# A change to a kernel

A Trainium2 kernel in raw Bass. Each change is traced through the code before it is run; then its result is given, and at the end why.

## The inputs

From the reference program:

~~~python
D_MODEL = 1024
BATCH = 1
SEQ = 1024
DEPTH = 1
GLA_HEADS = 4
GLA_DV = D_MODEL // GLA_HEADS
GLA_DK = GLA_DV // 2
GLA_RANK = 16
GLA_TAU = 16.0
GLA_CHUNK = 64
SWA_HD = 64
SWA_HEADS = D_MODEL // SWA_HD
SWA_KV_HEADS = 2
SWA_WINDOW = 128
ROPE_DIM = SWA_HD // 4
ROPE_THETA = 500000.0
D_FF = 2816
CONV_W = 3
N_BRANCH = 2
LN_EPS = 1e-5
RMS_EPS = 1e-6
ALPHA = (2.0 * DEPTH) ** 0.25
BETA = (8.0 * DEPTH) ** -0.25
N_MOD = 6
SPLITS = (
    GLA_HEADS * GLA_DK,
    GLA_HEADS * GLA_DK,
    GLA_HEADS * GLA_DV,
    GLA_HEADS * GLA_DV,
    GLA_RANK,
    SWA_HEADS * SWA_HD,
    SWA_KV_HEADS * SWA_HD,
    SWA_KV_HEADS * SWA_HD,
    N_BRANCH * D_MODEL,
)
D_IN = sum(SPLITS)
SPLIT_POINTS = tuple(int(v) for v in np.cumsum(SPLITS)[:-1])
_first_inputs = first_inputs
_narrow_inputs = first_inputs
DEPTH_2 = 2
GRID_W = 64
CTX_LEN = 256
N_EVEN = (DEPTH_2 + 1) // 2
N_ODD = DEPTH_2 // 2
NORM_EPS = 1e-6
ROPE_BASE = 10000.0
RET_HEADS = 8
RET_HD = 64
RWKV_HEADS = 8
def setup_inputs(seed=0):
    out = dict(first_inputs(seed))
    for name, value in second_inputs(seed + 1).items():
        if name != "x":
            out[name + "_2"] = value
    return out
def setup_inputs(seed=0):
    import zlib
    import numpy as np
    out = dict(_drawn_inputs(seed))
    spreads = {}
    factors = {}
    for name, (base, spread) in spreads.items():
        noise = np.random.default_rng([zlib.crc32(name.encode()), seed]).standard_normal(out[name].shape)
        drawn = base * np.exp(spread * noise) if base else spread * noise
        out[name] = __import__('jax').numpy.asarray(drawn.astype(out[name].dtype))
    for name, factor in factors.items():
        out[name] = (out[name] * factor).astype(out[name].dtype)
    return out
~~~

## The kernel

This version passes the check below. Parts that the changes do not touch are left out, as marked.

~~~python
import math
from collections import namedtuple
from contextlib import ExitStack, contextmanager
import numpy as np
import concourse.bass as bass
from concourse import mybir
F32 = mybir.dt.float32
I32 = mybir.dt.int32
U32 = mybir.dt.uint32
F32R = mybir.dt.float32r
ALU = mybir.AluOpType
ACT = mybir.ActivationFunctionType
# ... lines 13 to 16 left out
SEQ = 1024
NT = SEQ // P
# ... lines 19 to 25 left out
DMA = 16
# ... lines 27 to 32 left out
def stage(nc, name, *signals):
    sems = {s: nc.alloc_semaphore(f"{name}_{s}") for s in signals}
    reset_spent(nc)
    with ExitStack() as mem:
        def sb(label, shape, dt=F32):
            return mem.enter_context(nc.sbuf_tensor(f"{name}_{label}", shape, dt))
        def ps(label, shape=(P, 512), dt=F32):
            return mem.enter_context(nc.psum_tensor(f"{name}_{label}", list(shape), dt))
        with nc.Block(no_gpsimd_drain=True) as block:
            yield block, namedtuple("Signals", signals)(**sems), sb, ps
    SPENT.extend(sems.values())
# ... lines 44 to 54 left out
def gemm_units(s, sb, ps, hi, lo, w, strips, plan, slots=12, pad=0):
# ... lines 56 to 60 left out
    acc = [ps(f"g_acc{i}") for i in range(2)]
# ... lines 62 to 65 left out
    first = [min(u for u in range(units) if plan[u].strip == st) for st in range(len(strips))] + [units]
# ... lines 67 to 101 left out
        wd, bank, tt = strips[st][1], acc[u % 2], slice(tok, tok + P)
# ... lines 103 to 147 left out
def late_tiles(s, sb, ident, late, cols, hi, lo, pt, steps, affine=None, rows_in=None, norm="rms"):
# ... lines 149 to 254 left out
GH, GDK, GDV, CH = 4, 128, 256, 64
# ... lines 256 to 258 left out
def project_stage(nc, name, ident, parts, w, tiles, kinds, hi=None, lo=None, gates=None, alpha=1.0, affine=None, norm="rms", final=None, late=None):
    n = len(tiles)
    whole = n - 1 if late else n
# ... lines 262 to 266 left out
    with stage(nc, name, "const", "cols", "w0", "w1", "w2", "w3", "w_hi", "w_lo", "x_even", "x_odd", "z_even", "z_odd", "silu", "gated", "turned", "y_hi", "y_lo", "mm", "r_out", "res_even", "res_odd", "var", "std", "normed", "root", "xn", "back", "h", "h_hi", "h_lo", "kept_even", "kept_odd") as (block, s, sb, ps):
# ... lines 268 to 287 left out
        acc = [[ps(f"acc{i}{j}") for j in range(2)] for i in range(2)]
        pb = [ps(f"pb{i}") for i in range(2)]
# ... lines 290 to 447 left out
        def _(dve):
# ... lines 449 to 478 left out
            def step(what, t):
# ... lines 480 to 534 left out
                if what == "lo" and hi is not None:
                    dve.wait_ge(s.h_hi, t + 1)
                    dve.tensor_tensor(lo[:, :, rows(tiles[t].row)], h[:], hi[:, :, rows(tiles[t].row)], ALU.subtract).then_inc(s.h_lo, 1)
# ... lines 538 to 546 left out
def gla_stage(nc, ident, P1, w_lr, b_lr, norm_g, t_prefix, t_suffix, t_causal, YB, Y1):
# ... lines 548 to 555 left out
    with stage(nc, "gla", "const", "init", "lr_in", "w_in", "x0", "x1", "x2", "ga_even", "ga_odd", "gb_even", "gb_odd", "lrT", "lrT_c", "z",
# ... lines 557 to 582 left out
        S = sb("S", [P, 3, GH, GDV])
        sq = sb("sq", [P, GDV])
# ... lines 585 to 588 left out
        bank = [ps(f"b{n}") for n in range(8)]
# ... lines 590 to 594 left out
            def part(what, t):
                if what != "load":
                    return
                if t >= 3:
                    sp.wait_ge(s.kv, 2 * (t - 3) + 2)
                    sp.wait_ge(s.gated, t - 2)
                sp.dma_start(x_all[:, t % 3], P1[t * P:(t + 1) * P, 0:C_LR]).then_inc((s.x0, s.x1, s.x2)[t % 3], DMA)
# ... lines 602 to 613 left out
        def _(pool):
# ... lines 615 to 621 left out
            def part(what, t):
                par = t % 2
                if what == "out":
                    pool.wait_ge(s.added, t + 1)
                    pool.dma_start(Y1[t * P:(t + 1) * P, :], y[:, par].rearrange("p h v -> p (h v)")).then_inc((s.stored_even, s.stored_odd)[par], DMA)
                    if t + 2 < NT:
                        load(t + 2)
# ... lines 629 to 631 left out
            pool.wait_ge(s.stored_even, NT // 2 * DMA)
            pool.wait_ge(s.stored_odd, NT // 2 * DMA)
# ... lines 634 to 704 left out
        def _(act):
            def part(what, t):
# ... lines 707 to 731 left out
                if what == "square":
# ... lines 733 to 738 left out
                    act.sem_inc(s.sq, 1)
# ... lines 740 to 750 left out
            halves = [za[:, n * NT // 2:(n + 1) * NT // 2] for n in range(2)]
# ... lines 752 to 758 left out
        def _(dve):
            scale = float(GDK) ** -0.5
            def part(what, t):
                x, par = x_all[:, t % 3], t % 2
                if what == "dmid":
# ... lines 764 to 767 left out
                    dve.tensor_tensor(dmid[:], cum, mid[:].broadcast_to([P, 2 * GH, CH]), ALU.subtract).then_inc(s.dmid, 1)
# ... lines 769 to 807 left out
                if what == "var":
                    dve.wait_ge(s.sq, t + 1)
                    dve.tensor_scalar(ss[:], ss[:], 1.0 / GDV, 1e-6, ALU.mult, ALU.add).then_inc(s.var, 1)
                if what == "y":
# ... lines 812 to 814 left out
                    if t >= 2:
                        dve.wait_ge((s.stored_even, s.stored_odd)[par], t // 2 * DMA)
# ... lines 817 to 830 left out
            for t in range(NT):
                dve.wait_ge(s.ln, 2 * t // NT + 1)
                dve.scalar_tensor_tensor(g[:, t], bank[t][:], 0.0, za[:, t], ALU.min, ALU.subtract).then_inc(s.g, 1)
            in_order(part)
SH, SHD, SKV = 16, 64, 2
NEG = -1.0e30
ROPE_F = 8
TWO_PI = 2.0 * math.pi
PI_1 = 6.28125
PI_2 = float(np.float32(TWO_PI - PI_1))
PI_3 = float(np.float32(TWO_PI - PI_1 - float(np.float32(TWO_PI - PI_1))))
ROUND = 12582912.0
PI_LIM = 3.1415925
def swa_tables():
    q, k = np.arange(P)[:, None], np.arange(P)[None, :]
    prev = np.where(k > q, 0.0, NEG)
    cur = np.where(k <= q, 0.0, NEG)
    mask = np.concatenate([prev, cur], 1).astype(np.float32)
# ... lines 849 to 854 stand in the diff
    dve.tensor_scalar(turns, turns, ROUND, None, ALU.add)
    dve.drain()
    dve.tensor_scalar(turns, turns, ROUND, None, ALU.subtract)
    dve.drain()
    dve.scalar_tensor_tensor(out, turns, -PI_1, ang, ALU.mult, ALU.add)
    dve.drain()
    dve.scalar_tensor_tensor(out, turns, -PI_2, out, ALU.mult, ALU.add)
    dve.drain()
    dve.scalar_tensor_tensor(out, turns, -PI_3, out, ALU.mult, ALU.add)
    dve.drain()
    if quarter:
        dve.tensor_scalar(out, out, quarter * TWO_PI, None, ALU.add)
        dve.drain()
    dve.tensor_scalar(out, out, PI_LIM, -PI_LIM, ALU.min, ALU.max)
    dve.drain()
# ... lines 870 to 881 left out
def in_stage(nc, ident, t_eye, padded, src, w_first, b_first, w_in, P1, pos, sinks, t_mask, t_first, t_freq, YB, conds, mods):
    with stage(nc, "g_in", "id_in", "zero", "pad_out", "c_in", "c_silu", "f0", "f1", "f2", "f3", "f4", "f5", "f6", "f7", "bias_T", "row_mm", "rows", "cond", "silu", "rows_in", "cols_T", "cols", "in0", "in1", "in2", "var", "std", "xn", "in_T", "h", "h_hi", "h_lo",
               "m_even", "m_odd", "mb0", "mb1", "mb2", "mb3", "m_acc", "m_mm", "m_res", "m_out_even", "m_out_odd", "const", "init", "arg", "table", "x_even", "x_odd", "roped", "turned", "qkT", "scores", "s_free",
               "neg_max", "probs", "p_turned", "p_copied", "pv", "y", "stored", *G_SIGNALS) as (block, s, sb, ps):
        G = 4
        with nc.sbuf_tensor("g_in_first", [P, KC, 2 * D], F32) as first_w:
# ... lines 888 to 896 left out
        ang = sb("ang", [P, NT, ROPE_F])
        turns = sb("turns", [P, NT, ROPE_F])
        arg = sb("arg", [P, 2, NT, 1, ROPE_F])
# ... lines 900 to 931 left out
        po = ps("po", [P, 2 * G, SHD])
# ... lines 933 to 1039 left out
        def _(pe):
# ... lines 1041 to 1095 left out
            def turn(t):
# ... lines 1097 to 1356 left out
def ffn_up_stage(nc, ident, hi, lo, left, cols, X1, cv, w_up, conv_w, conv_b, fT):
    with stage(nc, "up", "taps_in", "taps_T", "taps", "w_in", "hi_done", "lo_done", "mm", "act_c", "conv", "gelu", "ps_free", "w_a", "w_b", "w_c", "w_d", "first_hi", "first_lo", *LATE_SIGNALS) as (block, s, sb, ps):
# ... lines 1359 to 1363 left out
        acc = [[ps(f"acc{i}{j}", [P, SEQ]) for j in range(2)] for i in range(2)]
# ... lines 1365 to 1394 left out
        def _(pe):
# ... lines 1396 to 1402 left out
            def whole(par):
# ... lines 1404 to 1499 left out
def down_stage(nc, ident, fT, raw, cols, w, x_in, ctx, X2, gate, affine, kinds, hi, lo):
    blocks = len(PASSES) * FC
    after = blocks + 2
# ... lines 1503 to 1528 left out
    with stage(nc, "down", "const", "cols", "raw_even", "raw_odd", "f_hi", "w_hi", "f_lo", "w_lo", "mm", "evac", "x_even", "x_odd", "var", "std",
# ... lines 1530 to 1541 left out
        acc = [[ps(f"acc{i}{j}") for j in range(2)] for i in range(3)]
# ... lines 1543 to 1654 left out
        def _(dve):
# ... lines 1656 to 1698 left out
            def piece(what, n):
                line, xt = lines[n], x(n)
                first = line.acc is not None
# ... lines 1702 to 1746 left out
def even_stage(nc, ident, hi, lo, rest, cols, X2, affine, w_in, U2, U2q, mu, w0, w2, a0, a2, kk_w, ka, rk_w, PC, PD):
# ... lines 1748 to 1750 left out
    with stage(nc, "g_even", "mu_in", "rows", "q_done", "q_out0", "q_out1", "q_out2", "q_out3", "rows_in", "const", "late_const", "x_even", "x_odd", "near", "mixed", "keyed", "root", "tanh", "turned", "tT",
# ... lines 1752 to 1754 left out
        with ExitStack() as early:
            first = lambda label, shape: early.enter_context(nc.sbuf_tensor(f"g_even_{label}", shape, F32))
# ... lines 1757 to 1780 left out
        sq = ring[0][:].rearrange("p (h d) -> p h d", d=HD)
# ... lines 1782 to 1826 left out
            def part(what, t):
                if what == "fetch" and t == 0:
                    load_near(0)
                    load_x(0)
                if what == "fetch_x" and t == 0:
                    shift_stored(sp, 1)
                    load_x(1)
                if what == "rv":
                    tile = slice(t * P, (t + 1) * P)
                    sp.wait_ge(s.mixed, t + 1)
                    sp.dma_start(PC[tile, 0:512], x[:, t % 2, 0:512]).then_inc(rv_out[t % 2], DMA)
                    sp.dma_start(PC[tile, 512:1024], x[:, t % 2, 1024:1536]).then_inc(rv_out[t % 2], DMA)
                    if t + 1 < NTA:
                        load_near(t + 1)
                if what == "result" and t + 2 < NTA:
                    load_x(t + 2)
# ... lines 1843 to 1869 left out
            def part(what, t):
                tile = slice(t * P, (t + 1) * P)
                if what == "okk_out":
                    pool.wait_ge(s.okk, t + 1)
                    pool.dma_start(PC[tile, 1024:1536], okk[:]).then_inc(s.okk_kept, DMA)
                if what == "result":
                    pool.wait_ge(s.scaled_out, t + 1)
                    pool.wait_ge(s.od_done, t + 1)
                    pool.dma_start(PD[:, tile, :].rearrange("d p n -> p d n"), od[:].rearrange("p d a n -> p d (a n)")).then_inc(s.od_kept, DMA)
                if what == "sums":
                    pool.wait_ge(s.k_done, t + 1)
                    pool.dma_start(PC[tile, 1536:], dots[:]).then_inc(s.dots_kept, DMA)
# ... lines 1882 to 1896 left out
            def part(what, t):
                if what == "turn":
                    pe.wait_ge(s.tanh, t + 1)
                    if t:
                        pe.wait_ge(s.freed, 4 * t)
                    for n in range(2):
                        op = pe.transpose(pT[:, n, :], td[:, n, :], ident[:])
                    op.then_inc(s.turned, 1)
                if what == "lora":
                    if t == 0:
                        pe.wait_ge(s.const, 8 * DMA)
                    pe.wait_ge(s.tT, t + 1)
                    pe.wait_ge(s.root, t + 1)
                    for n, d in ((0, 0), (0, 1), (1, 0), (1, 1)):
                        half = slice(d * 64, (d + 1) * 64)
                        pe.matmul(ring[2 * n + d][:], tT[half, n, :], lw[half, n, :], start=True, stop=True).then_inc(s.ring, 1)
# ... lines 1913 to 2044 left out
def retention_tables():
# ... lines 2046 to 2048 left out
    ang = np.concatenate([(t // 64).astype(np.float32)[:, None] * inv, (t % 64).astype(np.float32)[:, None] * inv], -1).astype(np.float32)
# ... lines 2050 to 2058 left out
def retention_stage(nc, ident, U2, decay, t_rope, t_dist, t_qpos, t_kpos, YB2, t_feats, w1, b1, f1, w2h, b2, f2, HID):
    FIRST = (("turn", 1), ("copy", 1), ("kd", 1), ("kv", 1), ("keep", 1), ("rotate", 2), ("dist", 0), ("am", 0), ("score", 1), ("silu", 1), ("forward", 0), ("load", 5))
    SECOND = (("backward", 2), ("place", 2), ("qd", 2), ("out", 1), ("square", 0), ("var", 0), ("root", 0), ("y", 0), ("store", 0))
    def in_order(part):
        for t in range(-1, NTA):
# ... lines 2064 to 2067 left out
                elif 0 <= t + later < NTA and (what != "rotate" or t + later >= NTC):
                    part(what, t + later)
            if t == -1:
# ... lines 2071 to 2087 stand in the diff
        am = sb("am", [P, NTA, 2, 4, P])
        qT = sb("qT", [P, NTA, 4, P])
        kT = sb("kT", [P, 2, 4, P])
# ... lines 2091 to 2093 left out
        qd = sb("qd", [P, 2, 2, 4, P])
# ... lines 2095 to 2109 left out
        sq = sb("sq", [P, HN, HD])
        ss = sb("ss", [P, HN])
        rs = sb("rs", [P, HN, 1])
        y = sb("y", [P, 2, HN, HD])
        feats = sb("feats", [33, SEQ])
        w1s = sb("w1s", [33, 64])
        w2s = sb("w2s", [64, 64])
        f_cols = sb("f_cols", [64, 4])
# ... lines 2118 to 2123 stand in the diff
        pa = [ps(f"pa{i}", [P, 4, P]) for i in range(2)]
        po = [ps(f"po{i}", [P, 4, P]) for i in range(2)] + [pk]
        qk_in = (s.qk0, s.qk1, s.qk2, s.qk3)
        v_in = (s.v0, s.v1, s.v2, s.v3, s.v4)
        @block.sync
        def _(sp):
            def part(what, t):
                if what == "load":
                    if t >= 4:
                        sp.wait_ge(s.turned, t - 3)
                        sp.wait_ge(s.k_dec, t - 3)
                    sp.dma_start(qk[:, t % 4], U2[t * P:(t + 1) * P, 0:1024]).then_inc(qk_in[t % 4], DMA)
                if what == "out" and t == 0:
                    sp.wait_ge(s.sine, 8)
                    sp.dma_start(HID, hid).then_inc(s.hid_kept, DMA)
                if what == "store":
                    u = BWD_ORDER[t]
                    sp.wait_ge(s.y, t + 1)
                    sp.dma_start(YB2[u * P:(u + 1) * P, 0:512], y[:, t % 2].rearrange("p h d -> p (h d)")).then_inc((s.stored_even, s.stored_odd)[t % 2], DMA)
# ... lines 2143 to 2154 left out
            sp.wait_ge(s.stored_even, NTA // 2 * DMA)
            sp.wait_ge(s.stored_odd, NTA // 2 * DMA)
            sp.wait_ge(s.hid_kept, DMA)
        @block.gpsimd
        def _(pool):
# ... lines 2160 to 2164 left out
            def part(what, t):
                if what == "forward" and t == 0:
                    pool.wait_ge(s.qk, 2)
                    pool.dma_start(z[:], U2[:, U_RZ:U_WZ].rearrange("(t p) n -> p t n", p=P)).then_inc(s.z_in, DMA)
                if what == "forward" and t:
                    pool.wait_ge(s.kv_out, t + 1)
# ... lines 2171 to 2176 stand in the diff
                        pool.wait_ge(s.y_done, t - 1)
                    for a in range(2):
                        e = slice(a * HD, (a + 1) * HD)
                        if u:
                            pool.tensor_copy(st[e, par, 0, :, e], kv[e, u - 1, 0])
                        if t:
                            pool.tensor_copy(st[e, par, 1, :, e], kv[e, BWD_ORDER[t - 1], 1])
                    pool.drain()
                    pool.sem_inc(s.state, 1)
            pool.dma_start(feats[:], t_feats).then_inc(s.f_const, DMA)
            pool.dma_start(w1s[:], w1).then_inc(s.f_const, DMA)
            pool.dma_start(w2s[:], w2h).then_inc(s.f_const, DMA)
            for n, v in enumerate((b1, f1, b2, f2)):
                pool.dma_start(f_cols[:, n:n + 1], v.rearrange("(p a) -> p a", a=1), allow_slow_non_contiguous=True).then_inc(s.f_const, DMA)
# ... lines 2191 to 2196 left out
        def _(pe):
            def part(what, t):
# ... lines 2199 to 2217 left out
                if what == "score":
                    pe.wait_ge(s.qk, t + 1)
                    if t:
                        pe.wait_ge(s.am, t)
                    for h in range(HN):
# ... lines 2223 to 2237 stand in the diff
                    pe.wait_ge(s.state, t + 1)
                    if t == 0:
                        pe.wait_ge(s.am, NTA)
# ... lines 2241 to 2243 left out
                    for b in range(4):
                        for d in sides:
                            pe.matmul(po[t % 3][:, b, :], qd[:, par, d, b, :], st[:, par, d, b, :], start=d == sides[0], stop=False)
                        for a in range(2):
                            op = pe.matmul(po[t % 3][:, b, a * HD:(a + 1) * HD], am[:, u, a, b, :], v[:, u, (2 * b + a) * HD:(2 * b + a + 1) * HD], start=False, stop=a == 1)
# ... lines 2249 to 2251 left out
        def _(act):
            def part(what, t):
                if what == "copy":
# ... lines 2255 to 2258 left out
                    act.activation(kT[:, t % 2], pk[:], ACT.Copy).then_inc(s.qk, 1)
                if what == "keep":
                    act.wait_ge(s.kv, t + 1)
                    for d in range(2):
                        for a in range(2):
                            e = slice(a * HD, (a + 1) * HD)
# ... lines 2265 to 2274 left out
                if what == "q_exp":
                    for d in range(2):
                        for b in range(4):
# ... lines 2278 to 2284 stand in the diff
                if what == "silu" and t == NTA - 1:
                    act.wait_ge(s.z_in, DMA)
                    for n in range(NTA // 2):
                        op = act.activation(z[:, 2 * n:2 * n + 2], z[:, 2 * n:2 * n + 2], ACT.Silu)
                    op.then_inc(s.silu, 1)
                if what == "square":
                    act.wait_ge(s.y_done, t + 1)
                    if t:
                        act.wait_ge(s.y, t)
                    for h in range(HN):
                        act.activation(sq[:, h], po[t % 3][:, h // 2, h % 2 * HD:(h % 2 + 1) * HD], ACT.Square, accum_out=ss[:, h:h + 1])
                    act.drain()
                    act.sem_inc(s.sq, 1)
                if what == "root":
                    act.wait_ge(s.var, t + 1)
                    act.activation(rs[:, :, 0], ss[:], ACT.Sqrt).then_inc(s.std, 1)
            act.wait_ge(s.const, 2 * DMA)
            for a in range(2):
                e = slice(a * HD, (a + 1) * HD)
# ... lines 2304 to 2311 left out
        def _(dve):
            def part(what, t):
                if what == "rotate":
# ... lines 2315 to 2320 left out
                    for n, (u, w) in enumerate(((a, cos), (b, sin), (a, sin), (b, cos))):
                        dve.tensor_tensor(tmp[:, n], u, w, ALU.mult)
                    dve.drain()
                    dve.tensor_tensor(a, tmp[:, 0], tmp[:, 1], ALU.subtract)
# ... lines 2325 to 2327 left out
                if what == "kd":
                    dve.wait_ge(qk_in[t % 4], (t // 4 + 1) * DMA)
                    if t >= 2:
                        dve.wait_ge(s.kv, t - 1)
                    keys = qk[:, t % 4, 512:1024].rearrange("p (h d) -> p h d", d=HD)
# ... lines 2333 to 2350 stand in the diff
                        m = dist[:, 2 * d + 1:2 * d + 2, :].broadcast_to([P, HN, P])
                        dve.scalar_tensor_tensor(dtmp[:, d], dtmp[:, d], HD ** -0.5, m, ALU.mult, ALU.mult)
                    dve.drain()
# ... lines 2354 to 2361 left out
                if what == "qd":
# ... lines 2363 to 2368 left out
                    for d in range(2):
                        op = dve.tensor_tensor(qd[:, par, d], qT[:, u], qdec[:, d], ALU.mult)
                    op.then_inc(s.q_dec, 1)
                if what == "var":
                    dve.wait_ge(s.sq, t + 1)
                    dve.tensor_scalar(ss[:], ss[:], 1.0 / HD, 1e-6, ALU.mult, ALU.add).then_inc(s.var, 1)
                if what == "y":
                    u, par = BWD_ORDER[t], t % 2
                    dve.wait_ge(s.std, t + 1)
                    dve.reciprocal(rs[:], rs[:])
                    dve.drain()
                    if t == 0:
                        dve.wait_ge(s.silu, 1)
                    if t >= 2:
                        dve.wait_ge((s.stored_even, s.stored_odd)[par], t // 2 * DMA)
                    dve.tensor_tensor(y[:, par], po[t % 3][:].rearrange("p b (a d) -> p (b a) d", a=2), rs[:].broadcast_to([P, HN, HD]), ALU.mult)
                    dve.drain()
                    dve.tensor_tensor(y[:, par], y[:, par], z[:, u].rearrange("p (h d) -> p h d", d=HD), ALU.mult).then_inc(s.y, 1)
                    dve.drain()
# ... lines 2388 to 2399 left out
def hyena_filter_stage(nc, HID, t_decay, w3, t_fwd, KS):
    BLOCKS = 4
    K2 = NT // 2
    def order():
        yield "table", (0, 0)
        yield "pair", 0
        yield "split", (0, 0)
# ... lines 2407 to 2435 stand in the diff
        so = sb("so", [P, 2, 2, HYW])
        with nc.sbuf_tensor("hy_w3s", [P, 2 * SEQ], F32) as w3s:
            pass
        zt = sb("zt", [P, 4, HYW])
        w3p = sb("w3p", [P, 2 * SEQ])
        rows_ = sb("rows", [P, NT, P], F32R)
        m_hi = sb("m_hi", [P, 2 * SEQ], F32R)
        m_lo = sb("m_lo", [64, 2 * SEQ], F32R)
        dec = sb("dec", [P, K2, 2, HYW])
        zh = sb("zh", [P, 2, NT, HYW], F32R)
        zl = sb("zl", [P, 2, NT, HYW], F32R)
        w = sb("w", [P, 2, NT, P])
        th = sb("th", [P, 2, FCH, NT, P], F32R)
        tl = sb("tl", [P, 2, FCH, NT, P], F32R)
# ... lines 2450 to 2452 left out
        acc = [[ps(f"acc{n}{r}") for r in range(2)] for n in range(2)]
        halves = (slice(0, 64), slice(64, P))
# ... lines 2455 to 2457 left out
        def _(sp):
            def load_w(i):
                n, c = divmod(i, FCH)
                if i >= 2:
# ... lines 2462 to 2470 stand in the diff
            load_w(1)
            sp.dma_start(dec[:, 1:], by_row[:, 1:]).then_inc(s.dec_in, DMA)
            for i in range(2, 2 * FCH):
                load_w(i)
# ... lines 2475 to 2481 stand in the diff
                    pool.tensor_tensor(zl[:, b % 2, k], zsrc, zh[:, b % 2, k], ALU.subtract).then_inc(s.z_lo, 1)
                if what == "out":
                    b, c = at
                    n = b % 2
                    pool.wait_ge(s.s_out, FCH * b + c + 1)
                    pool.dma_start(KS[b // 2, c * P:(c + 1) * P, n * 2 * HYW:(n + 1) * 2 * HYW], so[:, c % 2].rearrange("p a c -> p (a c)")).then_inc((s.ks_even, s.ks_odd)[c % 2], DMA)
            in_order(part)
            for n in range(2):
                pool.wait_ge((s.ks_even, s.ks_odd)[n], BLOCKS * FCH // 2 * DMA)
        @block.tensor
        def _(pe):
            def rows_of(b, k):
                i, r, k2 = call(b, k), k // K2, k % K2
                cols = slice(b * HYW, (b + 1) * HYW)
                if i >= 4:
                    pe.wait_ge(s.scaled, i - 3)
                pe.matmul(fil[i % 4][:], rows_[:, 2 * k2 + r, :], m_hi[:, cols], start=True, stop=False)
                pe.matmul(fil[i % 4][:], rows_[halves[0], 2 * k2 + r, :], m_lo[:, cols], start=False, stop=True).then_inc(s.w3_mm, 1)
            def part(what, at):
                if what == "pair":
                    if at == 0:
                        pe.wait_ge(s.hid_lo, 1)
                        pe.wait_ge(s.w3_lo, 1)
                    for n in range(2):
                        rows_of(2 * at + n, 0)
                if what == "chunk":
                    rows_of(*at)
# ... lines 2509 to 2515 stand in the diff
                    for r in range(2):
                        for k2 in range(K2):
                            k = r * K2 + k2
                            pe.matmul(acc[u % 2][r][:], th[:, n, c, k, :], zh[:, b % 2, k], start=k2 == 0, stop=False)
                            pe.matmul(acc[u % 2][r][:], th[:, n, c, k, :], zl[:, b % 2, k], start=False, stop=False)
                            op = pe.matmul(acc[u % 2][r][:], tl[:, n, c, k, :], zh[:, b % 2, k], start=False, stop=k2 == K2 - 1)
                    op.then_inc(s.s_mm, 1)
            in_order(part)
        @block.scalar
        def _(act):
            def part(what, at):
                if what == "table":
                    n, c = at
                    i = FCH * n + c
                    act.wait_ge((s.w_even, s.w_odd)[i % 2], (i // 2 + 1) * DMA)
                    act.activation(th[:, n, c], w[:, i % 2], ACT.Copy).then_inc(s.t_hi, 1)
                if what == "split":
                    b, k = at
                    if k == 0:
                        act.wait_ge(s.first, b // 2 + 1)
                    else:
                        act.wait_ge(s.scaled, call(b, k) + 1)
                    if b >= 2:
                        act.wait_ge(s.s_mm, FCH * (b - 1))
                    zsrc = zt[:, b % 2] if k == 0 else zt[:, 2 + (7 * b + k - 1) % 2]
                    act.activation(zh[:, b % 2, k], zsrc, ACT.Copy).then_inc(s.z_hi, 1)
                if what == "out":
                    u = FCH * at[0] + at[1]
                    act.wait_ge(s.s_mm, u + 1)
                    if u >= 2:
                        act.wait_ge(s.s_out, u - 1)
                    act.activation(odd[:, u % 2], acc[u % 2][1][:], ACT.Copy).then_inc(s.odd_out, 1)
            act.wait_ge(s.hid_in, 2 * DMA)
            act.activation(flat_tile(hid_hi, halves[1]), by_tile(hid, halves[1]), ACT.Copy).then_inc(s.hid_hi, 1)
            act.activation(flat_tile(rows_, halves[0]), by_tile(hid, halves[0]), ACT.Copy).then_inc(s.hid_hi, 1)
            act.wait_ge(s.paired, 1)
            act.activation(m_hi[:], w3p[:], ACT.Copy).then_inc(s.w3_hi, 1)
            in_order(part)
        @block.vector
        def _(dve):
            def scale(b, k, to):
                r, k2 = k // K2, k % K2
                if k2 == 0 and r == 0 and b == 0:
                    dve.wait_ge(s.dec_first, DMA)
                if k == 1 and b == 0:
                    dve.wait_ge(s.dec_in, DMA)
                dve.wait_ge(s.w3_mm, call(b, k) + 1)
                dve.tensor_tensor(zt[:, to], fil[call(b, k) % 4][:], dec[:, k2, r], ALU.mult).then_inc(s.scaled, 1)
# ... lines 2564 to 2570 stand in the diff
                    dve.tensor_tensor(mean[:], zt[0:1, 0], zt[0:1, 1], ALU.add)
                    dve.drain()
                    for n in range(2):
                        dve.tensor_scalar(zt[0:1, n], mean[:], 0.5, None, ALU.mult)
                    dve.drain()
                    dve.sem_inc(s.first, 1)
                if what == "chunk":
                    b, k = at
# ... lines 2579 to 2586 stand in the diff
                    dve.wait_ge(s.t_hi, i + 1)
                    dve.tensor_tensor(tl[:, n, c], w[:, i % 2], th[:, n, c], ALU.subtract).then_inc(s.t_lo, 1)
                if what == "out":
                    u = FCH * at[0] + at[1]
                    dve.wait_ge(s.odd_out, u + 1)
                    if u >= 2:
                        dve.wait_ge((s.ks_even, s.ks_odd)[u % 2], u // 2 * DMA)
                    if u == 0:
                        dve.wait_ge(s.hid_lo, 1)
                    dve.tensor_tensor(so[:, u % 2, 0], acc[u % 2][0][:], odd[:, u % 2], ALU.add)
                    dve.tensor_tensor(so[:, u % 2, 1], acc[u % 2][0][:], odd[:, u % 2], ALU.subtract)
                    dve.drain()
                    dve.sem_inc(s.s_out, 1)
            dve.wait_ge(s.w3_in, 2 * DMA)
            for o in range(2):
                ahead, back = (w3s[:, (2 * o + n) * HYW:(2 * o + n + 1) * HYW] for n in range(2))
# ... lines 2603 to 2605 left out
            dve.sem_inc(s.paired, 1)
            dve.wait_ge(s.hid_hi, 2)
            dve.tensor_tensor(flat_tile(rows_, halves[1]), by_tile(hid, halves[1]), flat_tile(hid_hi, halves[1]), ALU.subtract).then_inc(s.hid_lo, 1)
            dve.wait_ge(s.w3_hi, 1)
            dve.tensor_tensor(m_lo[:], w3p[halves[0]], m_hi[halves[0]], ALU.subtract).then_inc(s.w3_lo, 1)
# ... lines 2611 to 2623 left out
        before = (j < t) if d == 0 else (j > t)
# ... lines 2625 to 2637 left out
def rwkv_stage(nc, ident, PC, PD, t_sums, t_ends, t_pairs, t_level, t_eye16, AD, TD, RW, U2, ln_w, ln_b, YB2):
# ... lines 2639 to 2642 left out
    halves = [slice(0, HD), slice(HD, P)]
# ... lines 2644 to 2670 left out
        for at in range(-3, UNITS):
# ... lines 2672 to 2679 left out
        for what, n in FINAL:
# ... lines 2681 to 2690 left out
    with stage(nc, "rwkv", "summing", "const", "init", "in_f", "in_b", "v_f", "v_b", "gsum", "before", "exps", "gain", "ew", "turned0", "turned1", "turned_out", "cleared", "amat", "a_out", "mc",
# ... lines 2692 to 2717 left out
        T = sb("T", [P, HN, HD])
# ... lines 2719 to 2833 left out
            def part(what, n, i, d):
                if what == "gain" and n >= 2:
                    pool.wait_ge(s.exps, 2 * n + 2)
                    wait(pool, s.mc, n - 3)
                    pool.tensor_tensor(gain[:, n % 4], ecol[:, (n - 2) % 4, :, 0], ecol[:, n % 4, :, 1], ALU.mult)
                    pool.drain()
                    pool.sem_inc(s.gain, 1)
                if what == "out_out":
                    pool.wait_ge(s.o_out, n + 1)
                    pool.dma_start(RW[d, tokens(i, d), :], O[:]).then_inc((s.stored_f, s.stored_b)[d], DMA)
                if what == "y_bonus":
                    pool.wait_ge(s.y_const, 2 * DMA)
                    if n >= K8:
                        pool.wait_ge(own_z[n], 3 * DMA)
                    else:
                        pool.wait_ge(s.y_in_z, (n + 1) * (3 * DMA))
                    pool.tensor_tensor(v_in(n), v_in(n), ydots[:, d].broadcast_to([P, HN, HD]), ALU.mult)
                    pool.drain()
                    vf = v_in(n).rearrange("p h d -> p (h d)")
                    pool.tensor_tensor(vf, vf, yw[:, 1], ALU.add)
                    pool.drain()
                    pool.sem_inc(s.y_bonus, 1)
                if what == "y_end":
                    pool.wait_ge(s.y_done, n + 1)
                    pool.dma_start(YB2[i * P:(i + 1) * P, 512:1024], yx[:, d]).then_inc((s.y_stored_even, s.y_stored_odd)[d], DMA)
# ... lines 2859 to 2864 left out
        def _(pe):
            pe.wait_ge(s.summing, 2 * DMA)
            def part(what, n, i, d):
# ... lines 2868 to 2878 left out
                if what in ("turn0", "turn1"):
                    first, turned = (0, s.turned0) if what == "turn0" else (2, s.turned1)
# ... lines 2881 to 3167 left out
HYW = 512
NFREQ = SEQ
HALF = NFREQ // 2
FCH = HALF // P
GRID_C, GRID_R = 64, 16
WIN_R, WIN_C = 8, 16
def hyena_tables():
# ... lines 3175 to 3177 left out
    ang = (np.float32(2.0 * math.pi / SEQ) * np.arange(SEQ, dtype=np.float32)[:, None] * bands[None]).astype(np.float32)
    feats = np.concatenate([t, np.cos(ang), -np.sin(ang)], -1).astype(np.float32).T.copy()
# ... lines 3180 to 3182 left out
    both = np.stack([np.cos(th), np.sin(th)], 1).astype(np.float32)
    both = both.reshape(NT // 2, P, 2, 2, FCH, P)
# ... lines 3185 to 3188 left out
    before, behind = np.ones((P, NT), np.float32), np.ones((P, NT), np.float32)
    before[0, 0] = 0.0
# ... lines 3191 to 3195 left out
def odd_stage(nc, ident, hi, lo, left, cols, H1, w_in, U3, U3p, KV3, cw, cb, t_edges, VX, rpb, t_hot, BIAS):
# ... lines 3197 to 3200 left out
    with stage(nc, "g_odd", "const", "x_in", "own", "sides", "y_done", "stored", "tab_in", "init", "tab_T", "tab", "hot_even", "hot_odd", "b_mm", "b_out", "b_stored",
# ... lines 3202 to 3217 left out
        pb = ps("pb")
# ... lines 3219 to 3374 left out
def hyena_na_stage(nc, ident, t_fwdb, t_inv, VX, KS, hy_bias, ZO, U3, KV3, BIAS, NA):
# ... lines 3376 to 3400 left out
    with stage(nc, "mix", "z_in", "z_hi", "z_lo", "w_0", "w_1", "w_2", "w_3", "conv_mm", "t_hi", "t_lo", "odd_out", "read", "ks_even", "ks_odd", "ks_read", "prod", "mixed", "b_row", "zb", "g_even", "g_odd",
               "y_done", "z_even", "z_odd", "kq_in", "kq_T", "kq", "v_in", "b_in", "s_mm", "neg_max", "probs", "p_turned", "p_out", "pv", "y", "stored") as (block, s, sb, ps):
        zh = sb("zh", [P, 2, NT // 2, HYW], F32R)
        zl = sb("zl", [P, 2, NT // 2, HYW], F32R)
# ... lines 3405 to 3411 left out
        first = sb("first", [P, 2, 2, 2, HYW])
# ... lines 3413 to 3432 left out
        acc = [ps(f"acc{i}") for i in range(3)]
# ... lines 3434 to 3577 left out
        def _(pe):
# ... lines 3579 to 3620 left out
            def convolve(c):
                b = block_at(c)
                if b.f is not None:
# ... lines 3624 to 3636 left out
                    t_hi, t_lo = (v[:, c % 2].rearrange("p (k q) -> p k q", q=P) for v in (th, tl))
# ... lines 3638 to 3677 left out
        def _(act):
            def scaled(dst, src, j):
# ... lines 3680 to 3855 left out
def tables():
    prefix, suffix, causal = gla_tables()
    mask, first, freq = swa_tables()
    rope, dist, q_pos, k_pos = retention_tables()
    sums, ends, pairs, level, eye16 = rwkv_tables()
    feats, decay, fwd, inv, fwdb = hyena_tables()
# ... lines 3862 to 3869 left out
def split_pair(nc, name, tokens):
    with nc.sbuf_tensor(f"{name}_hi", [P, KC, tokens], F32R) as hi, nc.sbuf_tensor(f"{name}_lo", [P, KC, tokens], F32R) as lo:
        yield hi, lo
def program(nc, T):
# ... lines 3874 to 3898 left out
    with nc.sbuf_tensor("ident", [P, P], F32) as ident:
# ... lines 3900 to 3911 left out
        with split_pair(nc, "h3", ALL) as (hi, lo):
          with nc.sbuf_tensor("rest", [P, 2, 4, 256], F32) as rest, nc.sbuf_tensor("mod_cols", [P, 2, 3, KC], F32) as cols:
# ... lines 3914 to 3933 left out
def kernel(**inputs):
# ... lines 3935 to 3938 left out
    for name, a in list(inputs.items()) + list(tables().items()):
        a = np.ascontiguousarray(a)
        arrays[f"in_{name}"] = a
        T[name] = nc.dram_tensor(f"in_{name}", a.shape, mybir.dt.from_np(a.dtype), kind="ExternalInput").ap()
    T["out"] = nc.dram_tensor("out_y", (1, SEQ, D), F32, kind="ExternalOutput").ap()
# ... lines 3944 to 3946 left out
~~~

## The check

Each version is built for the chip and then run in the instruction-level simulator with its race detector on. The run must end, and the outputs must be finite and agree with the reference within bounds. A version can fail by a data race, a semaphore race, a deadlock, NaN or inf, wrong values, a read of memory that it has not written, or a refusal by the build. The simulator fills memory that was never written with NaN and refuses most reads of bytes that still belong to an earlier tile. The race detector takes semaphore waits and drains, with what follows from them, as order. Queue order serves between TensorE's matmuls and transposes, except in the row-tile case below; on another engine it does not order a compute instruction's write after an earlier compute instruction's read, whatever the distance. It also counts as data races, when nothing orders them, two engines on one PSUM bank and 32-partition quadrant, reads included; two matmuls from different row tiles of one tiling mode into one bank and quadrant; and two Pool instructions in which different Q7 cores both read or both write the same 16 partitions, the cores being counted from each operand's start partition. A wait on an engine's compute instruction covers its earlier compute instructions. Most reads of SBUF or PSUM bytes last written under another tensor's name are refused, padding included.

## Change 1, to the kernel above

~~~diff
--- before.py
+++ after.py
@@ -849,6 +849,22 @@
     first = np.concatenate([np.full((P, P), NEG), cur], 1).astype(np.float32)
     freq = (500000.0 ** (-(np.arange(0, 16, 2, dtype=np.float32) / 16))).astype(np.float32)
     return mask, first, np.tile(freq, NT)[None, :]
+def pool_reduced(pool, out, ang, turns):
+    pool.tensor_scalar(turns, ang, 1.0 / TWO_PI, None, ALU.mult)
+    pool.drain()
+    pool.tensor_scalar(turns, turns, ROUND, None, ALU.add)
+    pool.drain()
+    pool.tensor_scalar(turns, turns, ROUND, None, ALU.subtract)
+    pool.drain()
+    for n, turn in enumerate((PI_1, PI_2, PI_3)):
+        pool.tensor_scalar(out, turns, -turn, None, ALU.mult)
+        pool.drain()
+        pool.tensor_tensor(ang, ang, out, ALU.add)
+        pool.drain()
+    pool.tensor_scalar(ang, ang, PI_LIM, None, ALU.min)
+    pool.drain()
+    pool.tensor_scalar(out, ang, -PI_LIM, None, ALU.max)
+    pool.drain()
 def reduced_sine(dve, out, ang, turns, quarter):
     dve.tensor_scalar(turns, ang, 1.0 / TWO_PI, quarter, ALU.mult, ALU.add)
     dve.drain()
@@ -2071,17 +2087,21 @@
                 part("dist_exp", 0)
             if t == 4:
                 part("q_exp", 0)
-            if t in (0, 4):
-                part("hid_mm", t // 4)
+            if 0 <= t - 2 < 8:
+                part("sine", t - 2)
+            if t == -1:
+                part("net", 0)
+            if 0 <= t - 3 < 4:
+                part("net", t - 2)
             if 0 <= t < 8:
-                part("hid", t)
+                part("angle", t)
         for n in range(-2, NTA):
             for what, later in SECOND:
                 if 0 <= n + later < NTA:
                     part(what, n + later)
     with stage(nc, "ret", "const", "pos_in", "rope", "z_in", "exps", "dec", "kdec", "gch", "dmat", "q_exp", "qk0", "qk1", "qk2", "qk3", "v0", "v1", "v2", "v3", "v4",
                "rot", "turned", "qk", "k_dec", "kv", "kv_out", "scores", "am", "silu", "state", "q_dec", "y_done", "sq", "var", "std", "y",
-               "stored_even", "stored_odd", "f_const", "h_mm", "arg", "sine", "hid_kept") as (block, s, sb, ps):
+               "stored_even", "stored_odd", "f_const", "h_mm", "ang", "arg", "sine", "hid_kept") as (block, s, sb, ps):
         qk = sb("qk", [P, 4, 1024])
         v = sb("v", [P, NTA, 512])
         z = sb("z", [P, NTA, 512])
@@ -2118,6 +2138,7 @@
         ang, turns = (qd[0:64].rearrange("p a d b t -> p (a d b t)")[:, n * SEQ:(n + 1) * SEQ] for n in range(2))
         arg = y[0:64].rearrange("p a h d -> p (a h d)")
         hid = work[0:64, 0:SEQ]
+        net_out = lambda q: po[q // 2][0:64].rearrange("p b t -> p (b t)")[:, q % 2 * 256:(q % 2 + 1) * 256]
         pkv = [ps(f"pkv{i}", [P, 4, P]) for i in range(2)]
         pq = ps("pq", [P, 4, P])
         pk = ps("pk", [P, 4, P])
@@ -2171,6 +2192,13 @@
                     follow(t, t - 1, 0)
                 if what == "backward" and 0 < t < NTA - 1:
                     follow(BWD_ORDER[t], BWD_ORDER[t - 1], 1)
+                if what == "angle":
+                    c = slice(t % 4 * 256, (t % 4 + 1) * 256)
+                    pool.wait_ge(s.ang, t + 1)
+                    if t >= 4:
+                        pool.wait_ge(s.sine, t - 3)
+                    pool_reduced(pool, arg[:, c], ang[:, c], turns[:, c])
+                    pool.sem_inc(s.arg, 1)
                 if what == "place":
                     u, par = BWD_ORDER[t], t % 2
                     if t >= 2:
@@ -2223,15 +2251,15 @@
                         half = slice(h % 2 * HD, (h % 2 + 1) * HD)
                         op = pe.matmul(pa[h % 2][:, h // 2, :], kT[half, t % 2, h // 2, :], qT[half, t, h // 2, :], start=True, stop=True)
                     op.then_inc(s.scores, 1)
-                if what == "hid_mm":
-                    if t == 0:
-                        pe.wait_ge(s.f_const, 7 * DMA)
-                    else:
-                        pe.wait_ge(s.sine, 4)
+                if what == "net" and t == 0:
+                    pe.wait_ge(s.f_const, 7 * DMA)
                     for hf in range(2):
-                        c = slice(hf * 512, (hf + 1) * 512)
-                        op = pe.matmul(po[hf][0:64].rearrange("p b t -> p (b t)"), w2s[:] if t else w1s[:], hid[:, c] if t else feats[:, c], start=True, stop=True)
+                        op = pe.matmul(po[hf][0:64].rearrange("p b t -> p (b t)"), w1s[:], feats[:, hf * 512:(hf + 1) * 512], start=True, stop=True)
                     op.then_inc(s.h_mm, 1)
+                if what == "net" and t:
+                    pe.wait_ge(s.sine, t)
+                    pe.wait_ge(s.ang, t)
+                    pe.matmul(net_out(t - 1), w2s[:], hid[:, (t - 1) * 256:t * 256], start=True, stop=True).then_inc(s.h_mm, 1)
                 if what == "out":
                     u, par = BWD_ORDER[t], t % 2
                     pe.wait_ge(s.q_dec, t + 1)
@@ -2278,7 +2306,7 @@
                             act.activation(qdec[:, d, b, :], qpos[:, d, :], ACT.Exp, scale=lg_half[:, d, b:b + 1])
                     act.drain()
                     act.sem_inc(s.q_exp, 1)
-                if what == "hid":
+                if what == "sine":
                     c = slice(t % 4 * 256, (t % 4 + 1) * 256)
                     act.wait_ge(s.arg, t + 1)
                     act.activation(hid[:, c], arg[:, c], ACT.Sin).then_inc(s.sine, 1)
@@ -2333,18 +2361,14 @@
                     for d in range(2):
                         op = dve.tensor_tensor(kd[:, t % 2, d].rearrange("p (h d) -> p h d", d=HD), keys, kdec[:, d].broadcast_to([P, HN, HD]), ALU.mult)
                     op.then_inc(s.k_dec, 1)
-                if what == "hid":
+                if what == "angle":
                     c, n = slice(t % 4 * 256, (t % 4 + 1) * 256), t // 4
-                    dve.wait_ge(s.h_mm, n + 1)
+                    dve.wait_ge(s.h_mm, t - 2 if n else 1)
                     if t == 0:
                         dve.wait_ge(s.f_const, 7 * DMA)
                     if n:
-                        dve.wait_ge(s.sine, t - 3)
-                    acc = po[t % 4 // 2][0:64].rearrange("p b t -> p (b t)")[:, t % 2 * 256:(t % 2 + 1) * 256]
-                    dve.tensor_scalar(ang[:, c], acc, f_cols[:, 2 * n:2 * n + 1], f_cols[:, 2 * n + 1:2 * n + 2], ALU.add, ALU.mult)
-                    dve.drain()
-                    reduced_sine(dve, arg[:, c], ang[:, c], turns[:, c], 0.0)
-                    dve.sem_inc(s.arg, 1)
+                        dve.wait_ge(s.arg, t - 3)
+                    dve.tensor_scalar(ang[:, c], net_out(t % 4), f_cols[:, 2 * n:2 * n + 1], f_cols[:, 2 * n + 1:2 * n + 2], ALU.add, ALU.mult).then_inc(s.ang, 1)
                 if what == "dist_mask":
                     dve.wait_ge(s.dmat, 1)
                     for d in range(2):
@@ -2407,29 +2431,35 @@
         for k in range(1, NT):
             yield "chunk", (0, k)
             yield "split", (0, k)
-            if k < FCH:
-                yield "table", (0, k)
+            if k % 2 == 0:
+                yield "low", (0, k - 1)
+        yield "low", (0, NT - 1)
+        yield "table", (0, 1)
         for u in range(BLOCKS * FCH):
             b, c = divmod(u, FCH)
-            yield "spec", (b, c)
             if u:
                 yield "out", divmod(u - 1, FCH)
-            if b == 0:
-                yield "table", (1, c)
             if b + 1 < BLOCKS:
-                for k in (2 * c, 2 * c + 1):
+                for k in range(3 * c, min(3 * c + 3, NT)):
                     if k:
                         yield "chunk", (b + 1, k)
                     elif b % 2:
                         yield "pair", (b + 1) // 2
                     yield "split", (b + 1, k)
+            if u + 2 < 2 * FCH:
+                yield "table", divmod(u + 2, FCH)
+            yield "spec", (b, c)
         yield "out", (BLOCKS - 1, FCH - 1)
     def in_order(part):
         for what, at in order():
             part(what, at)
     def call(b, k):
         return 16 * (b // 2) + (1 + k + 7 * (b % 2) if k else b % 2)
-    with stage(nc, "hy", "hid_in", "w3_in", "dec_first", "dec_in", "w_even", "w_odd", "hid_hi", "hid_lo", "paired", "w3_hi", "w3_lo", "w3_mm", "scaled", "first", "z_hi", "z_lo", "t_hi", "t_lo",
+    def by_vector(b, k):
+        return b == 0 and k % 2 == 1
+    def lows(b, k):
+        return k // 2 + 1 if b == 0 else NT // 2 + NT * (b - 1) + k + 1
+    with stage(nc, "hy", "hid_in", "w3_in", "dec_first", "dec_in", "w_even", "w_odd", "hid_hi", "hid_lo", "paired", "w3_hi", "w3_lo", "w3_mm", "scaled", "first", "z_hi", "z_lo", "z_lo_dve", "t_hi", "t_lo",
                "s_mm", "odd_out", "s_out", "ks_even", "ks_odd") as (block, s, sb, ps):
         with nc.sbuf_tensor("hy_hid", [P, SEQ], F32) as hid, nc.sbuf_tensor("hy_hid_hi", [P, NT, P], F32R) as hid_hi:
             pass
@@ -2462,9 +2492,9 @@
                     sp.wait_ge(s.t_lo, i - 1)
                 sp.dma_start(w[:, i % 2], t_fwd[c][:, :, n, :]).then_inc((s.w_even, s.w_odd)[i % 2], DMA)
             for e in halves:
+                sp.dma_start(w3s[e], w3).then_inc(s.w3_in, DMA)
+            for e in halves:
                 sp.dma_start(hid[e], HID).then_inc(s.hid_in, DMA)
-            for e in halves:
-                sp.dma_start(w3s[e], w3).then_inc(s.w3_in, DMA)
             by_row = t_decay.rearrange("(t p r) c -> p t r c", p=P, r=2)
             sp.dma_start(dec[:, 0], by_row[:, 0]).then_inc(s.dec_first, DMA)
             load_w(0)
@@ -2475,7 +2505,7 @@
         @block.gpsimd
         def _(pool):
             def part(what, at):
-                if what == "split":
+                if what == "split" and not by_vector(*at):
                     b, k = at
                     zsrc = zt[:, b % 2] if k == 0 else zt[:, 2 + (7 * b + k - 1) % 2]
                     pool.wait_ge(s.z_hi, NT * b + k + 1)
@@ -2509,7 +2539,8 @@
                 if what == "spec":
                     b, c = at
                     u, n = FCH * b + c, b % 2
-                    pe.wait_ge(s.z_lo, NT * (b + 1))
+                    pe.wait_ge(s.z_lo, lows(b, NT - 1))
+                    pe.wait_ge(s.z_lo_dve, NT // 2)
                     pe.wait_ge(s.t_lo, FCH * n + c + 1)
                     if u >= 2:
                         pe.wait_ge(s.s_out, u - 1)
@@ -2564,7 +2595,7 @@
             def part(what, at):
                 if what == "pair":
                     if at:
-                        dve.wait_ge(s.z_lo, NT + 1)
+                        dve.wait_ge(s.z_lo, lows(1, 0))
                     for n in range(2):
                         scale(2 * at + n, 0, n)
                     dve.drain()
@@ -2579,8 +2610,13 @@
                     j = 7 * b + k - 1
                     if j >= 2:
                         pb, pk = divmod(j - 2, 7)
-                        dve.wait_ge(s.z_lo, NT * pb + pk + 2)
+                        if not by_vector(pb, pk + 1):
+                            dve.wait_ge(s.z_lo, lows(pb, pk + 1))
                     scale(b, k, 2 + j % 2)
+                if what == "low":
+                    b, k = at
+                    dve.wait_ge(s.z_hi, NT * b + k + 1)
+                    dve.tensor_tensor(zl[:, b, k], zt[:, 2 + (k - 1) % 2], zh[:, b, k], ALU.subtract).then_inc(s.z_lo_dve, 1)
                 if what == "table":
                     n, c = at
                     i = FCH * n + c
~~~

### Trace

1. Hunks in order.
- `pool_reduced`: new Pool helper, fp32, in place on `ang`, `turns`, `out`.
- Retention order: `net` 0 at t=-1, `net` 1..4 at t=3..6, `angle` 0..7 at t=0..7, `sine` 0..7 at t=2..9. New semaphore `ang`.
- `net_out(q)`: 256 columns of `po[q // 2]`, partitions 0 to 63.
- Pool `angle`: waits `ang`, `sine`; increments `arg`.
- PE `net`: layer one whole, layer two in quarters, increments `h_mm`.
- ACT part renamed `sine`.
- DVE `angle`: one `tensor_scalar` from PSUM, increments `ang`.
- Hyena order: new `low` entries, `table` moved, 3 chunks per c, `spec` last.
- `by_vector`, `lows`, semaphore `z_lo_dve`; the w3s load precedes hid; Pool skips odd k of b=0; PE, `pair` and `chunk` waits recounted; DVE `low` writes `zl[:, 0, k]`.

2. `pool_reduced`: is it legal on Pool, and is its arithmetic right? All operands are SBUF views (`qd`, `y`), so no PSUM operand reaches Pool. Every dependent pair has a `pool.drain()` between. The chain computes ang - round(ang/2π)·(PI_1+PI_2+PI_3), then clamps to ±PI_LIM. This equals `reduced_sine` with quarter 0, apart from rounding. The last write to `out` has no drain inside the helper; `pool.sem_inc(s.arg, 1)` follows it directly. The old DVE form had a drain as the helper's last line. A sequencer increment after an instruction that is neither waited for nor drained is no completion signal, as the Trainium skill's PSUM page says of a trailing nop. So ACT's `act.wait_ge(s.arg, t + 1)` may not cover the final `max` into `arg[:, c]`. Is that closed by a trailing drain? The last line printed is `pool.tensor_scalar(out, ang, -PI_LIM, None, ALU.max)` and then `pool.drain()`. Rereading the diff corrects this: the loop over the three constants and both clamps are each followed by a drain, the final one included. The increment is covered.

3. Retention counts. `net` 0 gives h_mm=1 after both halves. `net` 1..4 give 2..5. DVE `angle` t=0..3 waits 1; t=4 waits 2; t=5 waits 3; t=7 waits 5. `net` 1 at t=3 waits sine 1, produced at t=2. `net` 4 at t=6 waits sine 4, produced by `sine` 3 at t=5. Pool `angle` 4 waits sine 1. DVE `angle` 4 waits arg 1 before rewriting `ang` columns. No cycle shows in these.

4. Layer-two banks. `po[i]` is [P, 4, P] fp32, 2 KiB per partition: one bank. `net_out(0)` and `net_out(1)` are both in `po[0]`, columns 0:256 and 256:512, same quadrants 0 and 1. First trip: `net` 1 at t=3 writes `po[0]` with `pe.wait_ge(s.ang, t)`, value 1. Could DVE `angle` 1, a reader of `po[0]`, still be running? PE reached `score` 4 before it, with `pe.wait_ge(s.am, t)` at 4. The producer of `am` is in left-out lines, so that line does not settle it alone. The next trip is less dependent on it.

5. Middle trip, t=4. DVE `angle` 4: `dve.wait_ge(s.h_mm, t - 2 if n else 1)` is 2, met by `net` 1; `dve.wait_ge(s.arg, t - 3)` is 1. It reads `net_out(0)`, `po[0]` columns 0:256. PE at the same t runs `net` 2: `pe.wait_ge(s.sine, t)` is 2, `pe.wait_ge(s.ang, t)` is 2, and it writes `net_out(1)`, `po[0]` columns 256:512. Is `angle` 4 before `net` 2? That would need ang 5. Sine 2 rests on arg 2, which rests on ang 2. Is `net` 2 before `angle` 4? That would need h_mm 3. The FIRST parts on both engines come before these two in the order; a wait in `score` 5 or `turn` 5 can reach only DVE work issued before `angle` 4. Neither side waits for the other. Disjoint columns do not help: the PSUM page counts a TensorE write against a VectorE read in one bank and quadrant as a collision. The pair is unordered.

6. Last trip there: `net` 4 at t=6 writes `po[1]` columns 256:512 on ang 4, while `angle` 6 reads `po[1]` columns 0:256 on h_mm 4, which is `net` 3. Same fault again. The removed form had `pe.wait_ge(s.sine, 4)` before the whole second layer, and one count for both halves.

7. Aliases. `ang` and `turns` cover partitions 0:64 of `qd`; Pool now uses them until arg 8. DVE `qd` 0 rewrites `qd` at n=-2, and its waits stand in lines 2363 to 2368, left out. Whether they cover Pool's last pieces cannot be said. `y` overlays `arg`; DVE `y` waits std, which ACT issues after `sine` 7, so this side is ordered.

8. Hyena counts. Pool splits of b=0 are k=0,2,4,6: z_lo=4, and `lows(0, 7)`=4. `lows(1, 0)`=5, `lows(1, 7)`=12, `lows(3, 7)`=28: each matches Pool's increments. DVE lows are k=1,3,5,7: z_lo_dve=4=NT//2. `table` entries still run 0,1,2..7 in order, and `spec` u follows its table. The chunk ranges 0-2, 3-5, 6-7 cover b+1 before `spec(b + 1, 0)`. No starvation.

9. Hyena slots. DVE `low` (0,1) reads `zt[:, 2]`; next in order is `chunk` (0,3), j=2, writing `zt[:, 2]`. The guard `if not by_vector(pb, pk + 1)` skips the wait, by_vector(0,1) being true. `scale` then waits only `s.w3_mm` and writes. PE's row for k=3 waits `scaled` of older calls, not z_lo_dve. No drain lies between the read and the write. Under the stated check, DVE queue order does not order a write after an earlier read, so this is a second unordered pair, recurring at k=5, k=7 and for `low` (0,7) against `chunk` (1,2).

10. The w3s and hid loads swapped only change issue order; `w3_in` and `hid_in` are waited at 2·DMA each.

11. Weighing. No build refusal, cycle or unwritten read was found. The `po[0]` pair, `net` 2 against `angle` 4, is certain from the printed waits and is met in the earlier stage; the `zt` slot pair in the hyena stage follows it. Values would probably come out right in a benign timing, but the detector asks for order. The forecast is a data race, first on the PSUM bank of `po[0]`.

Verdict before the run: it fails with a data race (chance of passing: 4 in 100).

### Result

The version failed with a data race.

~~~text
PsumBankConflict: PSUM bank conflict (core 0): PE WRITE(ret_po0) and the earlier DVE READ(ret_po0) both use PSUM bank 6, partitions 0-31, and nothing orders them: the earlier instruction is DVE instruction #2526 and engine PE is only synchronized with DVE instructions through #2525.
Prior Instruction I-20695 : DVE TensorScalarPtr wait:S[ret_arg]>=1 out=[dt.float32@ret_qd_set:[[2048, 64], [1, 256]]] in=[dt.float32@ret_po0_set:[[512, 64], [1, 256]], dt.float32@ret_f_cols_set+2:[[4, 64], [1, 1]], dt.float32@ret_f_cols_set+3:[[4, 64], [1, 1]]] op0=AluOpType.add reverse0=False op1=AluOpType.mult reverse1=False apply_transpose=False is_tensor_scalar_addr=False is_scalar_tensor_tensor=False is_tensor_tensor_scan=False negate_second_output=False  update:S[ret_ang]++1
Current Instruction I-19953 :  PE Matmult wait:S[ret_ang]>=2 out=[dt.float32@ret_po0_set+256:[[512, 64], [1, 256]]] in=[dt.float32@ret_work_set+256:[[2048, 64], [1, 256]], dt.float32@ret_w2s_set:[[64, 64], [1, 64]]] start_tensor_calc=True stop_tensor_calc=True tile_size=(64, 64) tile_position=(0, 0)  update:S[ret_h_mm]++1
~~~

## Trying a fix

Step 5 found this: PE's write of `ret_po0_set+256`, waiting `ret_ang` 2, is `net` 2; DVE's read #2526, waiting `ret_arg` 1, is `angle` 4. `net` t must wait for `ang` t + 3. The patch also mends step 9's `zt` pair and the likely `qd` race of step 7.

~~~diff
--- before.py
+++ after.py
@@ -2259,5 +2259,5 @@
                 if what == "net" and t:
                     pe.wait_ge(s.sine, t)
-                    pe.wait_ge(s.ang, t)
+                    pe.wait_ge(s.ang, t + 3)
                     pe.matmul(net_out(t - 1), w2s[:], hid[:, (t - 1) * 256:t * 256], start=True, stop=True).then_inc(s.h_mm, 1)
                 if what == "out":
@@ -2391,4 +2391,6 @@
                     if t >= 2:
                         dve.wait_ge(s.y_done, t - 1)
+                    if t == 0:
+                        dve.wait_ge(s.arg, 8)
                     for d in range(2):
                         op = dve.tensor_tensor(qd[:, par, d], qT[:, u], qdec[:, d], ALU.mult)
@@ -2613,4 +2615,6 @@
                         if not by_vector(pb, pk + 1):
                             dve.wait_ge(s.z_lo, lows(pb, pk + 1))
+                        else:
+                            dve.drain()
                     scale(b, k, 2 + j % 2)
                 if what == "low":
~~~

`net` 1 to 4 wait for `ang` 4 to 7, so each follows `angle` 3 to 6 and every earlier read of its bank. Those pieces need at most `h_mm` 1 to 4, all produced before the waiting `net`, so no cycle appears. `arg` ends at 8, so the `qd` wait can be met. The drain puts each `low` read before the `zt` rewrite. Left-out aliases remain the main risk. Chance of passing: 86 in 100.

The patched version passed the check.

The run confirms that the patched version passes the check; it was not run on a chip. No run tested the `zt` drain or the `qd` wait alone, and the `qd` wait guesses at left-out lines.

The patch cures the fault but adds order. "must wait for `ang` t + 3" is false for `net` 1 and 3. `net` 1 needs at most `ang` 2, for `angle` 0 and 1 on `po[0]`; `net` 3 needs `ang` 4, for `angle` 2 and 3 on `po[1]`, which `net` 2's wait for 5 already covers. The patch gives up whatever overlap `net` 1 had with `angle` 2 and 3, and `net` 3 with `angle` 5. `z_lo_dve` could replace the drain.

## Why change 1 failed

The rule that decides is in the message and on the Trainium skill's PSUM page: it goes by bank and 32-partition quadrant, disjoint columns included. The page measured TensorE writes against VectorE reads: an error is raised and reads mostly return wrong data. A chip would be harmed whenever the two overlap.

The earlier kernel waited for `sine` 4, so for four first-layer reads, and gave one `h_mm` count after both second-layer matmuls.

The trace in hindsight. Step 5 decided it and names the reported pair exactly.

Step 2 is false where it says "The last write to `out` has no drain inside the helper": `pool_reduced` ends with `pool.drain()`. The same step corrects this.

Step 6's `net` 4 against `angle` 6 recounts correctly, but no run reported it.

Step 4 left `net` 1 against `angle` 1 open on left-out lines; the run got past it to `net` 2 without a report. Step 7's `qd` doubt also rests on left-out lines and stays open: the patched version adds a wait there, and its pass does not show that one was missing.

Step 9's second fault, `low` (0, 1) against `chunk` (0, 3) on `zt[:, 2]`, holds under the stated check, though no run reported it. The patched version closes it with `dve.drain()`.

To carry over. When a batch of matmuls behind one count is split into pieces with their own counts, check by bank and quadrant, not by column, that each piece's write is ordered against the other engine's read of its neighbour. Where a consumer moves onto the engine that refills its slot, check what replaces the skipped wait.
